# A change to a kernel

A Trainium2 kernel in Tile for eight cores. Each change is traced through the code before it is run; then its result is given, and at the end why.

## The inputs

From the reference program:

~~~python
D_MODEL = 1024
BATCH = 1
SEQ = 256
DEPTH = 2
GRID_W = 64
CTX_LEN = 256
HEAD_DIM = D_MODEL // 16
N_ATT_HEADS = 6
N_ATT_KV = 2
N_NA_HEADS = 4
N_RET_HEADS = 6
ATT_Q = N_ATT_HEADS * HEAD_DIM
ATT_KV = N_ATT_KV * HEAD_DIM
NA_W = N_NA_HEADS * HEAD_DIM
RET_W = N_RET_HEADS * HEAD_DIM
MIX_W = ATT_Q + NA_W + RET_W
IN_COLS = ATT_Q + 2 * ATT_KV + 3 * NA_W + 4 * RET_W
Q_BLOCK = 128
NA_WIN_ROWS = 8
NA_WIN_COLS = 16
RET_CHUNK = 128
ROPE_THETA = 10000.0
N_EXPERTS = 16
N_EXPERT_GROUPS = 4
TOP_GROUPS = 1
TOP_K = 2
D_EXPERT = 512
EPS = 1e-6
NEG_INF = -1e30
kernel_name = 'hybrid_diffusion_trunk'
_drawn_inputs = setup_float32
def setup_float32(seed: int = 0) -> dict:
    key = jax.random.key(0)
    ks = jax.random.split(key, 21)
    nrm = jax.random.normal
    f = jnp.float32
    sd = D_MODEL ** -0.5
    decay_init = jnp.log(2.0 ** (5.0 + jnp.arange(N_RET_HEADS, dtype=f)) - 1.0)
    return {
        'x': nrm(ks[0], (BATCH, SEQ, D_MODEL), f),
        'c': nrm(ks[1], (BATCH, D_MODEL), f),
        'ctx': nrm(ks[2], (BATCH, CTX_LEN, D_MODEL), f),
        'c_ctx': nrm(ks[3], (D_MODEL,), f),
        'w_ada': nrm(ks[4], (DEPTH, D_MODEL, 6 * D_MODEL), f) * (0.5 * sd),
        'b_ada': 0.02 * nrm(ks[5], (DEPTH, 6 * D_MODEL), f),
        'norm1_g': 1.0 + 0.02 * nrm(ks[6], (DEPTH, D_MODEL), f),
        'norm2_g': 1.0 + 0.02 * nrm(ks[7], (DEPTH, D_MODEL), f),
        'w_in': nrm(ks[8], (DEPTH, D_MODEL, IN_COLS), f) * sd,
        'q_norm_g': 1.0 + 0.02 * nrm(ks[9], (DEPTH, HEAD_DIM), f),
        'k_norm_g': 1.0 + 0.02 * nrm(ks[10], (DEPTH, HEAD_DIM), f),
        'na_rpb': 0.1 * nrm(ks[11], (DEPTH, N_NA_HEADS, 2 * NA_WIN_ROWS - 1, 2 * NA_WIN_COLS - 1), f),
        'ret_decay': decay_init[None, None, :] + 0.05 * nrm(ks[12], (DEPTH, 2, N_RET_HEADS), f),
        'mix_g': 1.0 + 0.02 * nrm(ks[13], (DEPTH, MIX_W), f),
        'w_out': nrm(ks[14], (DEPTH, MIX_W, D_MODEL), f) * MIX_W ** -0.5,
        'w_router': nrm(ks[15], (D_MODEL, N_EXPERTS), f) * sd,
        'b_router': 0.01 * nrm(ks[16], (N_EXPERTS,), f),
        'w_exp1': nrm(ks[17], (DEPTH, N_EXPERTS, D_MODEL, D_EXPERT), f) * sd,
        'w_exp3': nrm(ks[18], (DEPTH, N_EXPERTS, D_MODEL, D_EXPERT), f) * sd,
        'w_exp2': nrm(ks[19], (DEPTH, N_EXPERTS, D_EXPERT, D_MODEL), f) * D_EXPERT ** -0.5,
        'final_g': 1.0 + 0.02 * nrm(ks[20], (D_MODEL,), f),
    }
def setup_float32(seed=0):
    import zlib
    import numpy as np
    out = dict(_drawn_inputs(seed))
    spreads = {}
    factors = {'q_norm_g': 8.0, 'k_norm_g': 8.0, 'na_rpb': 2.988, 'mix_g': 2.745, 'final_g': 2.939}
    for name, (base, spread) in spreads.items():
        noise = np.random.default_rng([zlib.crc32(name.encode()), seed]).standard_normal(out[name].shape)
        drawn = base * np.exp(spread * noise) if base else spread * noise
        out[name] = __import__('jax').numpy.asarray(drawn.astype(out[name].dtype))
    for name, factor in factors.items():
        out[name] = (out[name] * factor).astype(out[name].dtype)
    return out
def setup_inputs():
    return {k: jnp.asarray(v).astype(jnp.bfloat16) for k, v in setup_float32(0).items()}
~~~

## The kernel

This version passes the check below. Parts that the changes do not touch are left out, as marked.

~~~python
import contextlib
import numpy as np
import ml_dtypes
from concourse import bass, mybir
from concourse.expressions_rust import smin, smax
F32 = mybir.dt.float32
BF = mybir.dt.bfloat16
FR = mybir.dt.float32r
F16 = mybir.dt.float16
I32 = mybir.dt.int32
AF = mybir.ActivationFunctionType
OP = mybir.AluOpType
AX = mybir.AxisListType
GROUPS = [list(range(8))]
CORES = ("core_a", "core_b", "hbm")
EPS = 1e-6
NEG = -1e30
def input_shard_spec():
    return {
        "mix_g": (None, CORES),
        "w_exp1": (None, CORES, None, None),
        "w_exp3": (None, CORES, None, None),
        "w_exp2": (None, CORES, None, None),
    }
def _consts():
# ... lines 26 to 34 left out
    cs = np.clip(col - 8, 0, 48)
    ok = (col[None] >= cs[:, None]) & (col[None] < cs[:, None] + 16)
    m = np.where(ok, 0.0, NEG).T
    mask = np.tile(m, (2, 1))
    J = np.zeros((128, 8))
    for rho in range(7):
        J[10 - rho, rho] = 1
    E = np.zeros((128, 192))
    for t in range(31):
        E[t, t + 48] = E[32 + t, t + 112] = 1
    iota = np.tile(np.arange(128), (128, 1))
    ums = []
    for T in (64, 32):
        U = np.zeros((128, 128))
# ... lines 49 to 54 left out
    row, colp = np.floor(t / 64), t % 64
    inv = (np.float32(10000.0) ** (-np.arange(16, dtype=np.float32) / 16)).astype(np.float32)
    C = np.zeros((128, 256), np.float32)
    S = np.zeros((128, 256), np.float32)
# ... lines 59 to 63 left out
    cf = np.concatenate([C, S], 1).astype(np.float32)
    p = np.arange(128)[:, None]
    q = np.arange(256)[None]
    df, db, mf, mb = [], [], [], []
    for kc in range(2):
# ... lines 69 to 77 left out
def kernel(tc, ins, outs):
# ... lines 79 to 97 left out
    with es:
        ET = mybir.EngineType
# ... lines 100 to 106 left out
        def ps(tag, shape=(128, 512), dt=F32, bufs=None):
            return pp.tile(list(shape), dt, name=tag, tag=tag, bufs=bufs)
        chain = []
        def bulk(out, in_):
            d = nc.sync.dma_start(out=out, in_=in_)
            if len(chain) >= 2:
                tc.add_manual_dep(d.ins, chain[-2].ins.name,
                                  mybir.DependencyInfo(mybir.DependencyClass.Sync, mybir.DependencyReason.DATA),
                                  reason="paced weight stream")
            chain.append(d)
        def hold_bulk(ins):
            chain.extend([ins, ins])
        r128 = lambda ap: ap.rearrange("(c p) -> c p", p=128)
        rowsA = cp.tile([16, 128], BF, name="rowsA")
        nc.scalar.dma_start(out=rowsA[0:8, :], in_=r128(ins["c"][0, :]))
        nc.sync.dma_start(out=rowsA[8:16, :], in_=r128(ins["c_ctx"][:]))
        cb = cp.tile([128, 1032], BF, name="cb")
# ... lines 124 to 130 left out
        xf = ap_.tile([128, 4, 1024], BF, name="xf", tag="big8a")
        nc.sync.dma_start(out=xf[:, 0:2, :], in_=ins["x"][0, :, :].rearrange("(b p) d -> p b d", p=128))
        nc.sync.dma_start(out=xf[:, 2:4, :], in_=ins["ctx"][0, :, :].rearrange("(b p) d -> p b d", p=128))
        rowsB = cp.tile([64, 128], BF, name="rowsB")
# ... lines 135 to 146 left out
        def load_ada(l, ms):
            if l not in w_ada:
                w_ada[l] = wp.tile([128, 6, 8, 128], BF, name="w_ada", tag="w_ada")
            src = ins["w_ada"][l, :, :].rearrange("(k p) (m c) -> p m k c", p=128, c=1024)
            for m in ms:
                bulk(w_ada[l][:, m, :, :], src[:, m, :, bass.ds(pid * 128, 128)])
        w_in, w_stage, w_out, w1, w3, w2 = [], [], [], [], [], []
        def load_win(l, gate):
            if not gate:
                if l == 0:
                    w_stage.append(ep.tile([128, 4, 8, 128], BF, name="w_stage", tag="H"))
            ws = w_stage[l]
            W = ins["w_in"][l, :, :].rearrange("(k p) c -> p k c", p=128)
# ... lines 160 to 167 left out
        def convert_win(l, parts):
            if len(w_in) == l:
                w_in.append(wp.tile([128, 4, 8, 128], FR, name="w_in", tag="w_in"))
            for i in parts:
                nc.gpsimd.tensor_copy(w_in[l][:, i, :, :], w_stage[l][:, i, :, :])
        def load_wout(l):
            wo = wp.tile([128, 8, 1024], BF, name="w_out", tag="w_out")
            src = ins["w_out"][l, :, :].rearrange("(k p) c -> p k c", p=128)
            for i in range(4):
                bulk(wo[:, 2 * i : 2 * i + 2, :], src[:, 2 * i : 2 * i + 2, :])
            w_out.append(wo)
        def load_experts(l, es_=(0, 1)):
            if 0 in es_:
                w1.append([]); w3.append([]); w2.append([])
            a1, a3, a2 = w1[l], w3[l], w2[l]
            for e in es_:
                for nm, lst, K in (("w_exp1", a1, 8), ("w_exp3", a3, 8), ("w_exp2", a2, 4)):
                    t1 = wp.tile([128, K, 4096 // K], BF, name=f"{nm}_{e}", tag=f"{nm}_{e}")
                    src = ins[nm][l, e, :, :].rearrange("(k p) c -> p k c", p=128)
                    for i in range(2):
                        ks = slice(i * K // 2, (i + 1) * K // 2)
                        bulk(t1[:, ks, :], src[:, ks, :])
                    lst.append(t1)
        load_ada(0, (0, 1))
        load_win(0, False)
        xs = ap_.tile([64, 1024], BF, name="xs", tag="kT")
        nc.sync.dma_start(out=cb[:, 384:1032], in_=cbd[:, 384:1032])
        nc.sync.dma_start(out=xs[0:32, :], in_=ins["x"][0, bass.ds(pid * 32, 32), :])
        nc.sync.dma_start(out=xs[32:64, :], in_=ins["ctx"][0, bass.ds(pid * 32, 32), :])
        load_win(0, True)
        cf = cp.tile([128, 512], F32, name="cf")
        bulk(cf[:], cfd[:, :])
        c16 = cp.tile([128, 3072], F16, name="c16")
# ... lines 201 to 204 left out
        rd_bf = cp.tile([128, 2, 2, 2], BF, name="rd_bf")
# ... lines 206 to 209 left out
        rpb_sb = cp.tile([15, 2, 2, 64], BF, name="rpb_sb")
# ... lines 211 to 216 left out
        wr_bf = cp.tile([128, 8, 16], BF, name="wr_bf")
        br_bf = cp.tile([64, 16], BF, name="br_bf")
        def load_router():
            nc.gpsimd.dma_start(out=wr_bf[:], in_=ins["w_router"][:, :].rearrange("(k p) e -> p k e", p=128))
            nc.gpsimd.dma_start(out=br_bf[:], in_=ins["b_router"][:].unsqueeze(0).broadcast_to([64, 16]))
        nc.scalar.preload_act_table_set("natural_log_exp_and_others")
        epst = cp.tile([128, 3], F32, name="epst")
# ... lines 224 to 226 left out
        fr_c = cp.tile([128, 640], FR, name="fr_c")
        onesf = cp.tile([128, 128], F32, name="onesf")
        nc.vector.memset(onesf[:], 1.0 / 1024)
        ones_bf = cp.tile([128, 128], BF, name="ones_bf")
        nc.vector.memset(ones_bf[:], 1.0)
        wn_f = ap_.tile([128, 2, 128], F32, name="wn_f", tag="rot1")
# ... lines 233 to 241 left out
        vpad = ap_.tile([128, 4, 2, 128], FR, name="vpad")
        wr = cp.tile([128, 8, 16], F32, name="wr")
        br = cp.tile([64, 16], F32, name="br")
        mods = {}
        cols = cp.tile([128, 80], F32, name="cols")
        s4 = cp.tile([128, 8, 4], BF, name="s4")
        def mod_matmul(l, ms):
            pm = ps("S", (128, len(ms), 4), bufs=2)
            for i, m in enumerate(ms):
                for k in range(8):
                    nc.tensor.matmul(pm[:, i, :], w_ada[l][:, m, k, :], s4[:, k, :], start=(k == 0), stop=(k == 7))
            return pm
        def mod_mine(l, ms, pm):
            n = len(ms)
            b0 = 56 + 6 * l + ms[0]
            mm = mod_tiles[l, ms[0]]
            nc.vector.tensor_reduce(mm[:], pm[:].rearrange("p m (v h) -> p m v h", h=2), axis=AX.X, op=OP.add)
            nc.vector.tensor_add(mm[:], mm[:], cols[:, b0 : b0 + n].unsqueeze(2).broadcast_to([128, n, 2]))
        def mod_alloc(l, ms):
            n = len(ms)
            mod_tiles[l, ms[0]] = cp.tile([128, n, 2], F32, name=f"mod_mine{l}{ms[0]}")
            return cp.tile([128, 8, 2 * n], F32, name=f"mod_all{l}{ms[0]}")
        def mod_send(cc, sem, l, ms, ma):
            mm = mod_tiles[l, ms[0]]
            inc = cc.remote_dma_broadcast_einops(ma[:], mm[:].rearrange("p m v -> p (m v)"), remote_sem=sem, repeat="R p f -> S p R f")
            def wait():
                cc.wait_inc(sem, inc, acquire=[ma[:]])
                md = mods.setdefault(l, {})
                for i, m in enumerate(ms):
                    md[("sh1", "sc1", "gt1", "sh2", "sc2", "gt2")[m]] = ma[:, :, 2 * i : 2 * i + 2]
            return wait
        xch = contextlib.ExitStack()
        es.enter_context(xch)
        def open_exchange(sems, *bufs):
            xch.close()
            return xch.enter_context(tc.collective(replica_groups=GROUPS, shared_outs=[b[:] for b in bufs], sems=sems))
        mod_tiles = {}
        def mod_coef(l, i):
            cA = cp.tile([128, 8, 2], F32, name=f"coef{l}{i}")
            g = cols[:, 16 + 16 * i + 8 * l : 24 + 16 * i + 8 * l].unsqueeze(2).broadcast_to([128, 8, 2])
            nc.vector.scalar_tensor_tensor(cA[:], mods[l][("sc1", "sc2")[i]], 1.0, g, op0=OP.add, op1=OP.mult)
            mods[l][("A1", "A2")[i]] = cA[:]
        def bc(v, n, sl=slice(0, 8)):
            k = sl.stop - sl.start
            return v[:, sl, 0:n].unsqueeze(3).broadcast_to([128, k, n, 32])
        def tok(t):
            return t.rearrange("p c (v j) -> p c v j", j=32)
        ssq = cp.tile([128, 4], F32, name="ssq")
        rhl = cp.tile([128, 4, 2], F32, name="rhl")
        rb = cp.tile([128, 4], BF, name="rb")
        junk = ap_.tile([128, 2, 1024], BF, name="junk", tag="big8b")
        Dx = ap_.tile([128, 8, 128], BF, name="Dx", tag="gs")
        tmp = cp.tile([128, 2, 8], F32, name="silu_t")
        cv = cols[:, 0:16].rearrange("p (v c) -> p v c", v=2)
        s4v = s4[:].rearrange("p c (v h) -> p v c h", h=2)
        def square_row(b, eng):
            if eng == "act":
                nc.scalar.activation(junk[:, 1, :], xf[:, b, :], AF.Square, accum_out=ssq[:, b : b + 1])
            else:
                nc.vector.scalar_tensor_tensor(junk[:, 0, :], xf[:, b, :], 1.0, xf[:, b, :], op0=OP.mult, op1=OP.mult, accum_out=ssq[:, b : b + 1])
        def rstd_diag(v):
            sl = slice(2 * v, 2 * v + 2)
            nc.scalar.activation(ssq[:, sl], ssq[:, sl], AF.Ln, bias=epst[:, 0:1], scale=1.0 / 1024)
            nc.scalar.activation(ssq[:, sl], ssq[:, sl], AF.Exp, scale=-0.5)
            nc.vector.tensor_copy(rb[:, sl], ssq[:, sl])
            nc.vector.tensor_copy(rhl[:, sl, 0], rb[:, sl])
            nc.vector.tensor_sub(rhl[:, sl, 1], ssq[:, sl], rhl[:, sl, 0])
            nc.vector.tensor_mul(Dx[:, 4 * v : 4 * v + 4, :], ident.unsqueeze(1).broadcast_to([128, 4, 128]),
                                 rhl[:, sl, :].rearrange("p b h -> p (b h)").unsqueeze(2).broadcast_to([128, 4, 128]))
        def warm(n):
            wps = ps("o", (128, 384))
            for _ in range(n):
                nc.tensor.matmul(wps[:], ident, cb[:, 0:384], start=True, stop=True)
        def first_mod():
            pr_a = ps("S", (128, 16), BF, bufs=2)
# ... lines 317 to 321 left out
            square_row(1, "act")
            nc.vector.tensor_scalar(tmp[:], tmp[:], 1.0, None, op0=OP.add)
            nc.vector.reciprocal(tmp[:], tmp[:])
            nc.vector.tensor_mul(tmp[:], tmp[:], cv)
# ... lines 326 to 343 left out
        G0 = ep.tile([128, 8, 2, 8, 32], FR, name="G", tag="G")
        xnT = G0[:].rearrange("p c v r j -> p c v (r j)")
        def normalised(v, p):
            pn = ps("A", (128, 2, 256), bufs=4)
            for i in range(2):
                c = 2 * p + i
                for b in range(2):
                    for h in range(2):
                        nc.tensor.matmul(pn[:, i, b * 128 : b * 128 + 128], xf[:, 2 * v + b, c * 128 : c * 128 + 128],
                                         Dx[:, 4 * v + 2 * b + h, :], start=(i == 0 and b == 0 and h == 0), stop=(h == 1), skip_group_check=True)
            return pn
        pxn = {}
        for p in range(4):
# ... lines 357 to 360 left out
            for c in (2 * p, 2 * p + 1):
                for v in range(2):
# ... lines 363 to 366 left out
                    else:
                        nc.vector.tensor_scalar(xnT[:, c, v, :], i_, a_, b_, op0=OP.mult, op1=OP.add)
        x = sp.tile([128, 8, 64], F32, name="xT")
        pxt = ps("S", (128, 8, 64), BF, bufs=2)
        for c in range(8):
            nc.tensor.transpose(pxt[:, c, :], xs[:, c * 128 : (c + 1) * 128], ident[0:64, 0:64])
        nc.scalar.copy(x[:], pxt[:])
        lg = cp.tile([128, 2, 2, 2], F32, name="lg")
        lt = cp.tile([128, 2, 2, 2], F32, name="lt")
# ... lines 376 to 379 left out
        biasT = [cp.tile([128, 2, 2, 256], BF, name=f"biasT{l}") for l in range(2)]
        def na_rows():
            nc.gpsimd.tensor_copy(rpb_sb[:, :, :, 32:63], rpb_sb[:, :, :, 0:31])
            p1 = ps("A", (63, 4, 8), bufs=4)
            for i in range(4):
                nc.tensor.matmul(p1[:, i, :], rpb_sb[:, i // 2, i % 2, 0:63], Jc, start=True, stop=True)
            s1 = cp.tile([63, 4, 6], BF, name="na_s1")
            nc.vector.tensor_copy(s1[0:32, :, :], p1[0:32, :, 1:7])
            nc.vector.tensor_copy(s1[32:63, :, :], p1[32:63, :, 0:6])
            return s1
        def na_tables(s1):
            for b in range(4):
                pb = ps("A", (128, 16, 4, 8), bufs=4)
                for i in range(16):
                    q = b * 16 + i
                    nc.tensor.matmul(pb[:, i, :, 0:6], Ec[:, 63 - q : 191 - q], s1[:], start=True, stop=True, skip_group_check=True)
                warm(2)
                for l in range(2):
# ... lines 398 to 403 left out
        def ret_table(l):
            M = ap_.tile([128, 4, 2, 256], F32, name="retM", tag="big8a")
            tb = ap_.tile([128, 4, 256], F32, name="ret_tb", tag="big8b")
# ... lines 407 to 417 left out
        def attention(role, l, nv, G, ysend, arm_mod):
# ... lines 419 to 422 left out
            A = lambda shape=(128, 512): ps("A", shape, bufs=4)
            S_ = lambda shape=(128, 512): ps("S", shape, bufs=2)
            if l == 0:
                for h in range(2):
                    pad = vpad[:, :, h, 64 - 64 * h : 128 - 64 * h]
                    nc.gpsimd.tensor_scalar(pad, ident[:, 0:64].unsqueeze(1).broadcast_to([128, 4, 64]), 0.0, 1.0 if soft else 0.0, op0=OP.mult, op1=OP.add)
            if role == "ret":
                M = ret_table(l)
            pq, pk = S_(), S_()
            for c in range(8):
                nc.tensor.matmul(pq[:, 0:nq], wi[:, 0, c, :], hv[:, c, 0:nv, :], start=(c == 0), stop=(c == 7))
                nc.tensor.matmul(pk[:], wi[:, 1, c, :], hv[:, c, :, :], start=(c == 0), stop=(c == 7))
            pv = A((128, 4, 128))
            def vproj(kc):
                v, r0 = divmod(kc, 2)
                for c in range(8):
                    nc.tensor.matmul(pv[:, kc, :], hv[:, c, v, r0 * 128 : r0 * 128 + 128], wi[:, 2, c, :], start=(c == 0), stop=(c == 7))
            def vstore():
                nc.scalar.copy(vpad[:, :, 0, 0:64], pv[:, :, 0:64])
                nc.scalar.copy(vpad[:, :, 1, 64:128], pv[:, :, 64:128])
            qT = ap_.tile([128, 512], FR, name="qT", tag="qT")
            kT = ap_.tile([128, 512], FR, name="kT", tag="kT")
            if role == "att":
                z = [(pq, nq, qT, cols[:, 70 + l : 71 + l]), (pk, 512, kT, cols[:, 72 + l : 73 + l])]
                sqs, rstds, pmss = [], [], []
                for i, (p, w, dst, g) in enumerate(z):
                    sq = ap_.tile([128, 512], FR, name="asq", tag=("asq", "osq")[i])
# ... lines 450 to 452 left out
                for i, (p, w, dst, g) in enumerate(z):
                    pms = A()
                    nc.tensor.matmul(pms[:, 0:w], blk_r, sqs[i][:, 0:w], start=True, stop=True)
                    rstd = ap_.tile([128, 512], F32, name="arstd", tag=("arstd", "big8b")[i])
                    nc.scalar.activation(rstd[:, 0:w], pms[:, 0:w], AF.Ln, bias=epst[:, 0:1])
# ... lines 458 to 461 left out
                qn = ap_.tile([128, 2, 256], FR, name="qn", tag="qn")
                rot = ap_.tile([128, 2, 256], F32, name="rot", tag="gs")
                t1 = ap_.tile([128, 2, 256], F32, name="rot1", tag="big8a")
                prot = A((128, 2, 256))
                for i, (p, w, dst, g) in enumerate(z):
                    nc.vector.scalar_tensor_tensor(qn[:, i, :], p[:, 0:256], g, rstds[i][:, 0:256], op0=OP.mult, op1=OP.mult)
                    nc.tensor.matmul(prot[:, i, :], swap_r, qn[:, i, :], start=(i == 0), stop=True, skip_group_check=True)
                    if w > 256:
                        nc.vector.scalar_tensor_tensor(dst[:, 256:512], p[:, 256:512], g, rstds[i][:, 256:512], op0=OP.mult, op1=OP.mult)
# ... lines 471 to 476 left out
            else:
                nc.scalar.mul(qT[:, 0:nq], pq[:, 0:nq], 0.125)
                if role == "na":
                    nc.scalar.copy(kT[:], pk[:])
                else:
                    nc.vector.tensor_copy(kT[:], pk[:])
                vproj(0)
                if role == "na" and l == 0:
                    s1 = na_rows()
                for kc in range(1, 4):
                    vproj(kc)
                vstore()
                if role == "na" and l == 0:
                    na_tables(s1)
            if role == "ret":
# ... lines 492 to 494 left out
                gs = ap_.tile([128, 512], F32, name="gs", tag="gs")
# ... lines 496 to 499 left out
            def smax_mm(v, h, alloc):
                hp = slice(64 * h, 64 * h + 64)
                tiles = [alloc((128, 2, 256))] if v else [alloc(), alloc()]
                for qc in range(2):
                    q0 = v * 256 + qc * 128
                    if v:
                        nc.tensor.matmul(tiles[0][:, qc, :], qT[hp, q0 : q0 + 128], kT[hp, 256:512], start=True, stop=True, skip_group_check=True)
                    elif role == "att":
                        nc.tensor.matmul(tiles[qc][:], qT[hp, q0 : q0 + 128], kT[hp, :], start=True, stop=True)
                    else:
                        t = tiles[qc]
                        nc.tensor.matmul(t[:], qT[hp, q0 : q0 + 128], kT[hp, :], start=True, stop=False, skip_group_check=True)
                        for kc in range(2):
                            nc.tensor.matmul(t[:, kc * 128 : kc * 128 + 128], biasT[l][:, kc, h, qc * 128 : qc * 128 + 128],
                                             ident, start=False, stop=True, skip_group_check=True)
                return tiles
            def smax_red(tiles):
                negm = ap_.tile([128, 2], F32, name="negm", tag="negm", bufs=2)
                if len(tiles) == 1:
                    nc.vector.tensor_reduce(negm[:], tiles[0][:], axis=AX.X, op=OP.max, negate=True)
                else:
                    for qc in range(2):
                        nc.vector.tensor_reduce(negm[:, qc : qc + 1], tiles[qc][:], axis=AX.X, op=OP.max, negate=True)
                D = ap_.tile([128, 2, 128], BF, name="D", tag="D", bufs=4)
                nc.vector.tensor_mul(D[:], ident.unsqueeze(1).broadcast_to([128, 2, 128]), negm[:].unsqueeze(2).broadcast_to([128, 2, 128]))
                return D
            def st_mm(v, h, k2):
                hp = slice(64 * h, 64 * h + 64)
                pT = A((128, 2, 256))
                for i in range(2):
                    kc = k2 + i
                    nc.tensor.matmul(pT[:, i, :], kT[hp, kc * 128 : kc * 128 + 128], qT[hp, v * 256 : v * 256 + 256],
                                     start=i == 0, stop=not soft, skip_group_check=True)
                if role == "na" and v == 0 and k2 == 0:
                    nc.tensor.matmul(pT[:], ident, biasT[l][:, :, h, :], start=False, stop=False, skip_group_check=True)
                return pT
            def weights_(v, h, k2, pT, D):
                P = ap_.tile([128, 2, 256], FR, name="P", tag="P", bufs=3)
                if soft:
                    nc.tensor.matmul(pT[:], ones_bf[:], D[:].rearrange("p a b -> p (a b)").unsqueeze(1).broadcast_to([128, 2, 256]),
                                     start=False, stop=True, skip_group_check=True)
                    nc.scalar.activation(P[:], pT[:], AF.Exp)
                else:
                    mk = k2 if v == 0 else k2 - 2
                    nc.vector.tensor_mul(P[:], pT[:], M[:, mk : mk + 2, h, :])
                return P
            def pv_mm(v, h, k2, P):
                t = po[h] if soft else po[0]
                last = (k2 == 2) and (soft or h == 1)
                for i in range(2):
                    nc.tensor.matmul(t[:, v * 256 : v * 256 + 256], vpad[:, k2 + i, h, :], P[:, i, :],
                                     start=id(t) not in started, stop=last and i == 1, skip_group_check=True)
                    started.add(id(t))
            y = ap_.tile([128, 512], F32, name="y", tag="qn")
            osq = [ap_.tile([128, 2, 256], FR, name="osq", tag=t) for t in ("osq", "asq")]
            r_ = ap_.tile([128, 512], F32, name="hrstd", tag="arstd")
            def norm_sq(v):
                for h in range(len(po)):
                    nc.scalar.activation(osq[v][:, h, :], po[h][:, v * 256 : v * 256 + 256], AF.Square)
            def norm_a(v):
                qs = slice(v * 256, v * 256 + 256)
                pms = A()
                if soft:
                    for h in range(2):
                        nc.tensor.matmul(pms[:, 0:256], wnorm_r[h], osq[v][:, h, :], start=h == 0, stop=h == 1)
                    nc.scalar.activation(r_[:, qs], pms[:, 0:256], AF.Ln)
                else:
                    nc.tensor.matmul(pms[:, 0:256], blk_r, osq[v][:, 0, :], start=True, stop=True)
                    nc.scalar.activation(r_[:, qs], pms[:, 0:256], AF.Ln, bias=epst[:, 0:1])
                nc.scalar.activation(r_[:, qs], r_[:, qs], AF.Exp, scale=-0.5)
            def norm_b(v):
                qs = slice(v * 256, v * 256 + 256)
                g = cols[:, 68 + l : 69 + l]
                if soft:
                    for h in range(2):
                        hp = slice(64 * h, 64 * h + 64)
                        nc.vector.scalar_tensor_tensor(y[hp, qs], po[h][hp, qs], g[hp, :], r_[hp, qs], op0=OP.mult, op1=OP.mult)
                else:
                    nc.vector.tensor_mul(r_[:, qs], r_[:, qs], gs[:, qs])
                    nc.vector.scalar_tensor_tensor(y[:, qs], po[0][:, qs], g, r_[:, qs], op0=OP.mult, op1=OP.mult)
                yv = y[:, qs].rearrange("p (s j) -> p s j", j=32)
                nc.scalar.copy(ysend[:, :, v, 0, :], yv)
                nc.vector.tensor_sub(ysend[:, :, v, 1, :], yv, ysend[:, :, v, 0, :])
            D, T_, P = {}, {}, {}
            if nv == 2:
                if soft:
                    m1_ = [smax_mm(1, h, S_) for h in range(2)]
                    m0_ = smax_mm(0, 0, A)
                    for h in range(2):
                        D[1, h] = smax_red(m1_[h])
                    D[0, 0] = smax_red(m0_)
                for h in range(2):
                    T_[1, h] = st_mm(1, h, 2)
                for h in range(2):
                    P[1, h] = weights_(1, h, 2, T_[1, h], D.get((1, h)))
                if soft:
                    D[0, 1] = smax_red(smax_mm(0, 1, S_))
                for k2 in (0, 2):
                    T_[0, 0, k2] = st_mm(0, 0, k2)
                for h in range(2):
                    pv_mm(1, h, 2, P[1, h])
            else:
                if soft:
                    D[0, 0] = smax_red(smax_mm(0, 0, S_))
                for k2 in (0, 2):
                    T_[0, 0, k2] = st_mm(0, 0, k2)
                if soft:
                    D[0, 1] = smax_red(smax_mm(0, 1, S_))
            for k2 in (0, 2):
                P[0, 0, k2] = weights_(0, 0, k2, T_[0, 0, k2], D.get((0, 0)))
            if nv == 2:
                norm_sq(1)
            for k2 in (0, 2):
                T_[0, 1, k2] = st_mm(0, 1, k2)
            if nv == 2:
                norm_a(1)
            P[0, 1, 0] = weights_(0, 1, 0, T_[0, 1, 0], D.get((0, 1)))
            for k2 in (0, 2):
                pv_mm(0, 0, k2, P[0, 0, k2])
            P[0, 1, 2] = weights_(0, 1, 2, T_[0, 1, 2], D.get((0, 1)))
            for k2 in (0, 2):
                pv_mm(0, 1, k2, P[0, 1, k2])
            if nv == 2:
                norm_b(1)
                arm_mod()
            norm_sq(0)
            norm_a(0)
            norm_b(0)
        msk = {}
        def moe(l, T, H, gr, msend, after_select):
            mask = sp.tile([T, 8, 2], BF, name="mask", tag="mask")
            nc.vector.tensor_scalar(mask[:], gr[:], 0.0, None, op0=OP.is_gt)
            warm(10)
            ppos = ps("l", (128, 9, 2))
            nc.tensor.matmul(ppos[:, 1:9, :], ones_bf[0:T, :], mask[:, 0:1, :].broadcast_to([T, 8, 2]), start=True, stop=False, skip_group_check=True)
            nc.tensor.matmul(ppos[:, 0:8, :], Ums[T], mask[:], start=False, stop=False, skip_group_check=True)
            for R in range(1, 8):
                nc.tensor.matmul(ppos[:, R + 1 : 9, :], ones_bf[0:T, :], mask[:, R : R + 1, :].broadcast_to([T, 8 - R, 2]),
                                 start=False, stop=(R == 7), skip_group_check=True)
            posf = sp.tile([128, 9, 2], F32, name="posf", tag="posf")
            nc.vector.tensor_scalar(posf[:], ppos[:], 512.0, None, op0=OP.add)
            nc.vector.tensor_scalar(posf[:, 8, :], ppos[:, 8, :], 0.0, None, op0=OP.add)
            ghl = sp.tile([T, 8, 2, 2], BF, name="ghl", tag="ghl")
            nc.gpsimd.tensor_copy(ghl[:, :, :, 0], gr[:])
            nc.gpsimd.tensor_sub(ghl[:, :, :, 1], gr[:], ghl[:, :, :, 0])
            cnt = sp.tile([128, 2], I32, name="cnt", tag="cnt")
            msk[l] = (posf, ghl)
            nc.vector.tensor_reduce(cnt[:, 0:1], posf[:, 8, :], axis=AX.X, op=OP.max)
            nc.vector.tensor_scalar(cnt[:, 1:2], cnt[:, 0:1], 65, None, op0=OP.subtract)
            nc.vector.tensor_scalar(cnt[:, 1:2], cnt[:, 1:2], 6, None, op0=OP.arith_shift_right)
            moe_pass(l, T, H, msend, after_select)
            return cnt
        def moe_pass(l, T, H, msend, after_select):
            posf, ghl = msk[l]
            nh = 128 // T
            cq = 8 // nh
            N = 8 * T
            big = ap_.tile([128, 2, 2048], BF, name="selhg", tag="big8a")
            Sel = big[:, 0, :].rearrange("p (r e s) -> p r e s", r=8, e=2)
            hgT = big[:, 1, :].rearrange("p (c e s) -> p c e s", c=8, e=2)
            pos = posf[:, 0:8, :]
            for R in range(8):
                for e in range(2):
                    eng = nc.gpsimd if (2 * R + e) % 8 in (3, 6) else nc.vector
                    eng.tensor_scalar(Sel[:, R, e, :], iota_b, pos[:, R, e : e + 1], None, op0=OP.is_equal)
            warm(4)
            def gather(tiles):
                for ci in range(2):
                    for R in range(8):
                        for q, c0, t in tiles:
                            c = c0 + ci
                            nc.tensor.matmul(t[:, ci, :], H[q * T : q * T + T, R, c * 128 : c * 128 + 128],
                                             Sel[q * T : q * T + T, R, :, :].rearrange("p e s -> p (e s)"),
                                             start=(ci == 0 and R == 0), stop=(R == 7), skip_group_check=True)
                for i, (q, c0, t) in enumerate(tiles):
                    ch = q * cq + c0
                    eng = nc.vector.tensor_copy if i % 2 else nc.scalar.copy
                    eng(hgT[:, ch : ch + 2, :, :].rearrange("p c e s -> p c (e s)"), t[:])
            gt = lambda tag: ps(tag, (128, 2, 256), bufs={"A": 4, "S": 2}[tag])
            if nh == 2:
                for cp in range(2):
                    gather([(0, 2 * cp, gt("A")), (1, 2 * cp, gt("S"))])
            else:
                gather([(0, 0, gt("A")), (1, 0, gt("S")), (2, 0, gt("A")), (3, 0, gt("S"))])
            acts = []
            for e in range(2):
                pf = []
                for w, tag in ((w1, "A"), (w3, "S")):
                    t = ps(tag, (128, 4, 128), bufs={"A": 4, "S": 2}[tag])
                    for hc in range(4):
                        for c in range(8):
                            nc.tensor.matmul(t[:, hc, :], w[l][e][:, c, hc * 128 : hc * 128 + 128], hgT[:, c, e, :], start=(c == 0), stop=(c == 7))
                    pf.append(t)
                s_ = ap_.tile([128, 4, 128], F32, name="s_", tag="P", bufs=3)
                nc.scalar.activation(s_[:], pf[0][:], AF.Silu)
                a_ = ap_.tile([128, 4, 128], BF, name=f"act{e}", tag=("qT", "kT")[e])
                nc.vector.tensor_mul(a_[:], s_[:], pf[1][:])
                acts.append(a_)
            pg = ps("o", (128, 2, 2))
            for e in range(2):
                for R in range(8):
                    nc.tensor.matmul(pg[:, e, :], Sel[0:T, R, e, :], ghl[:, R, e, :], start=(R == 0), stop=(R == 7))
            gcol = sp.tile([128, 2], F32, name="gcol", tag="gcol")
            nc.vector.tensor_reduce(gcol[:], pg[:], axis=AX.X, op=OP.add)
            pst = ps("l", (128, 2, N), BF)
            for e in range(2):
                for R in range(8):
                    nc.tensor.transpose(pst[:, e, R * T : R * T + T], Sel[0:T, R, e, :], ident[0:T, 0:T])
            SelT = ap_.tile([128, 2, N], BF, name="SelT", tag="asq")
            nc.scalar.copy(SelT[:], pst[:])
            y2 = []
            for e in range(2):
                y = ap_.tile([128, 1024], BF, name=f"y2_{e}", tag=("arstd", "qn")[e])
                for hf in range(2):
                    py = ps("A", bufs=4)
                    for hc in range(4):
                        nc.tensor.matmul(py[:], acts[e][:, hc, :], w2[l][e][:, hc, hf * 512 : hf * 512 + 512], start=(hc == 0), stop=(hc == 3))
                    if hf:
                        nc.vector.tensor_scalar(y[:, 512:1024], py[:], gcol[:, e : e + 1], None, op0=OP.mult)
                    else:
                        nc.scalar.activation(y[:, 0:512], py[:], AF.Copy, scale=gcol[:, e : e + 1])
                y2.append(y)
            after_select()
            for d in range(8):
                po2 = ps("A", bufs=4)
                for e in range(2):
                    nc.tensor.matmul(po2[:, 0:N], y2[e][:, d * 128 : d * 128 + 128], SelT[:, e, :], start=(e == 0), stop=(e == 1))
                o_ = msend[:, d // 4, :, (d % 4) * T : (d % 4) * T + T]
                i_ = po2[:, 0:N].rearrange("p (s t) -> p s t", t=T)
                if d % 2:
                    nc.vector.tensor_copy(o_, i_)
                else:
                    nc.scalar.copy(o_, i_)
        def moe_over(l, T, H, msend):
            posf, ghl = msk[l]
            nh = 128 // T
            F = 1024 // nh
            N = 8 * T
            pos = posf[:, 0:8, :]
            nc.vector.tensor_scalar(pos, pos, -64.0, None, op0=OP.add)
            big = ap_.tile([128, 4, 1024], BF, name="selo", tag="big8a")
            Sel = big[:, 0, :].rearrange("p (r s) -> p r s", r=8)
            hg, hgT, y = big[:, 1, :], big[:, 2, :].rearrange("p (c s) -> p c s", c=8), big[:, 3, :]
            A = lambda shape=(128, 512), dt=F32: ps("A", shape, dt, bufs=4)
            S_ = lambda shape=(128, 512), dt=F32: ps("S", shape, dt, bufs=2)
            halves = (slice(0, 64), slice(64, 128))
            for R in range(8):
                for e in range(2):
                    nc.vector.tensor_scalar(Sel[:, R, halves[e]], iota_b[:, 0:64], pos[:, R, e : e + 1], None, op0=OP.is_equal)
            pgt = [A() for _ in range(2)]
            for R in range(8):
                for q in range(nh):
                    f = q * F
                    nc.tensor.matmul(pgt[f // 512][:, f % 512 : f % 512 + F], Sel[q * T : q * T + T, R, :], H[q * T : q * T + T, R, :],
                                     start=(R == 0 and f % 512 == 0), stop=(R == 7), skip_group_check=True)
            nc.vector.tensor_copy(hg[:, 0:512], pgt[0][:])
            nc.scalar.copy(hg[:, 512:1024], pgt[1][:])
            pt = S_((128, 8, 128), BF)
            for c in range(8):
                nc.tensor.transpose(pt[:, c, :], hg[:, c * 128 : c * 128 + 128], ident)
            nc.scalar.copy(hgT, pt[:])
            s_ = ap_.tile([128, 512], F32, name="so", tag="P", bufs=3)
            a_ = ap_.tile([128, 512], BF, name="acto", tag="qT")
            for e in range(2):
                p1, p3 = A(), S_()
                for t, w in ((p1, w1), (p3, w3)):
                    for c in range(8):
                        nc.tensor.matmul(t[:], hgT[:, c, :], w[l][e][:, c, :], start=(c == 0), stop=(c == 7))
                hp = halves[e]
                nc.scalar.activation(s_[hp, :], p1[hp, :], AF.Silu)
                nc.vector.tensor_mul(a_[hp, :], s_[hp, :], p3[hp, :])
            pat = A((128, 4, 128), BF)
            for hc in range(4):
                nc.tensor.transpose(pat[:, hc, :], a_[:, hc * 128 : hc * 128 + 128], ident)
            aT = ap_.tile([128, 4, 128], BF, name="actoT", tag="kT")
            nc.scalar.copy(aT[:], pat[:])
            pg = ps("o", (128, 2, 2))
            pst = ps("l", (128, N), BF)
            for R in range(8):
                nc.tensor.matmul(pg[:].rearrange("p e h -> p (e h)"), Sel[0:T, R, :], ghl[:, R, :, :].rearrange("p e h -> p (e h)"), start=(R == 0), stop=(R == 7))
                nc.tensor.transpose(pst[:, R * T : R * T + T], Sel[0:T, R, :], ident[0:T, 0:T])
            gcol = sp.tile([128, 2], F32, name="gcol", tag="gcol")
            nc.vector.tensor_reduce(gcol[:], pg[:], axis=AX.X, op=OP.add)
            SelT = ap_.tile([128, N], BF, name="SelTo", tag="asq")
            nc.scalar.copy(SelT[:], pst[:])
            for e in range(2):
                hp = halves[e]
                for hf in range(2):
                    py = A()
                    for hc in range(4):
                        nc.tensor.matmul(py[:], aT[:, hc, :], w2[l][e][:, hc, hf * 512 : hf * 512 + 512], start=(hc == 0), stop=(hc == 3))
                    nc.vector.tensor_scalar(y[hp, hf * 512 : hf * 512 + 512], py[hp, :], gcol[hp, e : e + 1], None, op0=OP.mult)
            for d in range(8):
                po2 = A()
                nc.tensor.matmul(po2[:, 0:N], y[:, d * 128 : d * 128 + 128], SelT[:], start=True, stop=True)
                o_ = msend[:, d // 4, :, (d % 4) * T : (d % 4) * T + T]
                nc.vector.tensor_add(o_, po2[:, 0:N].rearrange("p (s t) -> p s t", t=T), o_)
        for l in range(2):
            nv = 2 if l == 0 else 1
            T = 32 * nv
            md = mods[l]
            if l == 0:
                G = G0
            else:
                hm = sp.tile([128, 8, 64], FR, name="hm", tag="hm")
                xa1 = sp.tile([128, 8, 64], F32, name="xa1", tag="xa")
                sq1 = sp.tile([128, 8, 64], FR, name="sq1", tag="sq")
                for b in range(2):
                    sl = slice(4 * b, 4 * b + 4)
                    nc.scalar.activation(sq1[:, sl, :], x[:, sl, :], AF.Square)
                    nc.vector.tensor_mul(tok(xa1[:, sl, :]), tok(x[:, sl, :]), bc(md["A1"], 2, sl))
                pr = ps("S", (128, 64), bufs=2)
                for c in range(8):
                    nc.tensor.matmul(pr[:], ones1024_r, sq1[:, c, :], start=(c == 0), stop=(c == 7))
                rs = sp.tile([128, 64], F32, name="rs", tag="rs")
                nc.scalar.activation(rs[:], pr[:], AF.Ln, bias=epst[:, 0:1])
                nc.scalar.activation(rs[:], rs[:], AF.Exp, scale=-0.5)
                for b in range(2):
                    sl = slice(4 * b, 4 * b + 4)
                    nc.vector.tensor_mul(xa1[:, sl, :], xa1[:, sl, :], rs[:].unsqueeze(1).broadcast_to([128, 4, 64]))
                    nc.vector.tensor_add(tok(hm[:, sl, :]), tok(xa1[:, sl, :]), bc(md["sh1"], 2, sl))
                warm(14)
                for p in range(4):
                    sl = slice(2 * p, 2 * p + 2)
                    inc = cc.remote_dma_broadcast_einops(G[:, sl, :, :, :].rearrange("p c v r j -> p (c v) r j"),
                                                         hm[:, sl, :].rearrange("p c (v j) -> p (c v) j", j=32),
                                                         remote_sem=cc.sems[p], repeat="R p m j -> S p m R j")
                for p in range(4):
                    cc.wait_inc(cc.sems[p], inc, acquire=[G[:, 2 * p : 2 * p + 2, :, :, :]])
                hold_bulk(cc.last_trigger)
                load_experts(1)
            ysend = ep.tile([128, 8, nv, 2, 32], BF, name="ysend", tag="ysend")
            def arm_mod():
                if l == 0:
                    mod_mine(0, (2, 3, 4, 5), mod_matmul(0, (2, 3, 4, 5)))
            def arms():
                run = lambda role: attention(role, l, nv, G, ysend[:], arm_mod)
                if l == 0:
                    with tc.If(na > 0) as c1:
# ... lines 839 to 852 left out
            if l == 0:
                ma = mod_alloc(0, (2, 3, 4, 5))
                yr = ep.tile([128, 8, nv, 2, 32], BF, name="yr", tag="yr")
# ... lines 856 to 866 left out
            shb = sp.tile([128, 8, T], F32, name="shb", tag="shb")
            nc.gpsimd.tensor_copy(tok(shb[:]), bc(mods[l]["sh2"], nv))
            H = ep.tile([128, 8, 8 * T], BF, name="H", tag="H")
            gr = ep.tile([T, 8, 2], F32, name="gr", tag="gr")
            if l == 0:
                shared = ep.tile([128, 2, 4096], BF, name="wst_mr", tag="G")
# ... lines 873 to 876 left out
            else:
                mr = ep.tile([128, 2, 8, 4 * T], BF, name="mr", tag="G")
                fr = wp.tile([32, 8, 1024], BF, name="fr", tag="w_in")
# ... lines 880 to 885 left out
            x1 = sp.tile([128, 8, T], F32, name="x1", tag=f"x1_{l}")
            xa = sp.tile([128, 8, T], F32, name="xa", tag="xa")
            sq = sp.tile([128, 8, T], FR, name="sq", tag="sq")
            for b in range(2):
                pw = ps("A", (128, 4, T), bufs=4)
                for m in range(4):
                    d = b * 4 + m
                    for r in range(8):
                        for hl in range(2):
                            nc.tensor.matmul(pw[:, m, :], w_out[l][:, r, d * 128 : d * 128 + 128], yr[:, r, :, hl, :],
                                             start=(r == 0 and hl == 0), stop=(r == 7 and hl == 1))
                sl = slice(b * 4, b * 4 + 4)
                ta = sp.tile([128, 4, T], F32, name="ta", tag="ta", bufs=2)
# ... lines 899 to 905 left out
            lgc = sp.tile([T, 16], F32, name="lgc", tag="lgc")
# ... lines 907 to 910 left out
            rs = sp.tile([128, T], F32, name="rs", tag="rs")
# ... lines 912 to 916 left out
            prt = ps("o", (T, 1))
            nc.tensor.matmul(prt[:], rs[0:1, :], onesf[0:1, 0:1], start=True, stop=True)
            nh = 128 // T
            cq = 8 // nh
            hb = sp.tile([128, cq, nh, T], BF, name="hb", tag="hb")
            xh = sp.tile([128, 8, T], F32, name="xh", tag="hm")
            nc.vector.tensor_mul(xh[:], xa[:], rs[:].unsqueeze(1).broadcast_to([128, 8, T]))
            for q in range(nh):
                sl = slice(q * cq, q * cq + cq)
                nc.vector.tensor_add(hb[:, :, q, :].rearrange("p c (v j) -> p c v j", j=32), tok(xh[:, sl, :]), bc(md["sh2"], nv, sl))
            pth = ps("A", (128, cq, 128), BF, bufs=4)
            for c in range(cq):
                nc.tensor.transpose(pth[:, c, :], hb[:, c, :, :].rearrange("p q t -> p (q t)"), ident)
            h2b = ep.tile([128, cq * 128], BF, name="h2b", tag="ysend")
            nc.scalar.copy(h2b[:], pth[:].rearrange("p c d -> p (c d)"))
            inc = cc.remote_dma_broadcast_einops(H[:], h2b[:], remote_sem=cc.sems[0], repeat="R p f -> S p R f")
            cc.wait_inc(cc.sems[0], inc, acquire=[H[:]])
            rt = lambda nm, shp: sp.tile(shp, F32, name=nm, tag=nm)
            rst = rt("rst", [T, 1])
            nc.vector.tensor_scalar(rst[:], prt[:], 1024.0, None, op0=OP.mult)
            lgt = rt("lgt", [T, 16]); nm = rt("nm", [T, 1]); e = rt("e", [T, 4, 4]); eq = rt("eq", [T, 4, 4])
            m1 = rt("m1", [T, 4]); m2 = rt("m2", [T, 4]); gsc = rt("gsc", [T, 4]); gmx = rt("gmx", [T, 1])
            nc.vector.scalar_tensor_tensor(lgt[:], plg[:], rst[:], lgc[:], op0=OP.mult, op1=OP.add)
            nc.vector.tensor_reduce(nm[:], lgt[:], axis=AX.X, op=OP.max, negate=True)
            nc.scalar.activation(e[:].rearrange("p a b -> p (a b)"), lgt[:], AF.Exp, bias=nm[:])
            nc.scalar.preload_act_table_set("silu_and_others")
            nc.vector.tensor_reduce(m1[:], e[:], axis=AX.X, op=OP.max)
            nc.vector.tensor_tensor(eq[:], e[:], m1[:].unsqueeze(2).broadcast_to([T, 4, 4]), op=OP.is_ge)
            nc.vector.scalar_tensor_tensor(eq[:], eq[:], -4.0, e[:], op0=OP.mult, op1=OP.add)
            nc.vector.tensor_reduce(m2[:], eq[:], axis=AX.X, op=OP.max)
            nc.vector.tensor_add(gsc[:], m1[:], m2[:])
# ... lines 948 to 952 left out
            gsend = ep.tile([T, 8, 2], F32, name="gsend", tag="gsend")
# ... lines 954 to 956 left out
            if l == 0:
                hold_bulk(cc.last_trigger)
                load_win(1, False)
                load_win(1, True)
                load_ada(1, range(6))
                load_wout(1)
            msend = ap_.tile([128, 2, 8, 4 * T], BF, name="msend", tag="big8b")
            def prepare_next():
                if l == 0:
                    convert_win(1, range(4))
                    mod_mine(1, range(6), mod_matmul(1, range(6)))
                    mod_send(cc, cc.sems[4], 1, tuple(range(6)), ma)()
# ... lines 969 to 972 left out
            with tc.If(nc.values_load(cnt[0:1, 0:1], min_val=0, max_val=512) > 128):
                nc.vector.tensor_scalar(msk[l][0][:, 0:8, :], msk[l][0][:, 0:8, :], -64.0, None, op0=OP.add)
                with tc.For_i(0, nc.values_load(cnt[0:1, 1:2], min_val=0, max_val=6), 1):
                    moe_over(l, T, H, msend)
# ... lines 977 to 980 left out
            if l == 0:
                G = ep.tile([128, 8, 2, 8, 32], FR, name="G", tag="G")
                yr = ep.tile([128, 8, 1, 2, 32], BF, name="yr", tag="yr")
                cc = open_exchange(5, G, yr)
            nc.scalar.preload_act_table_set("natural_log_exp_and_others")
            xn = sp.tile([128, 8, T], F32, name="xn", tag=f"xn{l}")
            for b in range(2):
                pm_ = ps("A", (128, 4, T), bufs=4)
# ... lines 989 to 991 left out
                tb = sp.tile([128, 4, T], F32, name="tb", tag="ta", bufs=2)
# ... lines 993 to 995 left out
        sqf = sp.tile([128, 8, 32], FR, name="sqf", tag="sq")
        fo = sp.tile([128, 8, 32], F32, name="fo", tag="xa")
# ... lines 998 to 1004 left out
        rs = sp.tile([128, 32], F32, name="rsf", tag="rs")
        nc.scalar.activation(rs[:], pr[:], AF.Ln, bias=epst[:, 0:1])
        nc.scalar.activation(rs[:], rs[:], AF.Exp, scale=-0.5)
        fob = sp.tile([128, 8, 32], BF, name="fob")
# ... lines 1009 to 1012 left out
        fs = ep.tile([32, 1024], BF, name="fs")
# ... lines 1014 to 1019 left out
~~~

## The check

Each version is built for the chip and then run in the instruction-level simulator with its race detector on. The run must end, and the outputs must be finite and agree with the reference within bounds. A version can fail by a data race, a semaphore race, a deadlock, NaN or inf, wrong values, a read of memory that it has not written, or a refusal by the build. The simulator fills memory that was never written with NaN and refuses most reads of bytes that still belong to an earlier tile. Tile gives a tile its slot at its first write; tiles of one tag take their slots in the order in which the code first writes them, while other ready work may be reordered; a deadlock over slots is found when the kernel is built.

## Change 1, to the kernel above

~~~diff
--- before.py
+++ after.py
@@ -637,8 +637,8 @@
                 nc.tensor.matmul(ppos[:, R + 1 : 9, :], ones_bf[0:T, :], mask[:, R : R + 1, :].broadcast_to([T, 8 - R, 2]),
                                  start=False, stop=(R == 7), skip_group_check=True)
             posf = sp.tile([128, 9, 2], F32, name="posf", tag="posf")
-            nc.vector.tensor_scalar(posf[:], ppos[:], 512.0, None, op0=OP.add)
-            nc.vector.tensor_scalar(posf[:, 8, :], ppos[:, 8, :], 0.0, None, op0=OP.add)
+            nc.vector.tensor_scalar(posf[:], ppos[:], 576.0, None, op0=OP.add)
+            nc.vector.tensor_scalar(posf[:, 8, :], ppos[:, 8, :], 64.0, None, op0=OP.add)
             ghl = sp.tile([T, 8, 2, 2], BF, name="ghl", tag="ghl")
             nc.gpsimd.tensor_copy(ghl[:, :, :, 0], gr[:])
             nc.gpsimd.tensor_sub(ghl[:, :, :, 1], gr[:], ghl[:, :, :, 0])
~~~

### Trace

1. The hunk alters two immediates in `moe`.
   - `posf[:]` becomes `ppos + 576` instead of `+ 512`. It is [128, 9, 2] F32, read from the PSUM tile of tag "l".
   - `posf[:, 8, :]` becomes `ppos + 64` instead of `+ 0`.
   - Shapes, tags, banks and semaphores stay. Downstream readers are `cnt`, `Sel` in `moe_pass`, the `tc.If(... > 128)`, the `For_i` bound and `moe_over`.

2. Meaning of `posf`. Columns 0..7 receive counts of earlier ranks plus `Ums[T]` times `mask`; column 8 receives only the `ones_bf` terms, the total count n. The body of U is partly left out. The `+ 512.0` of the printed code fits a selected token at prefix − 512 and an unselected one at its prefix. On that reading a selected token now holds prefix + 64 and an unselected one at least 576. All are integers exact in F32.

3. Is `moe_pass` still consistent? `Sel` compares `iota_b` (0..127) with `pos`. Prefix 0 falls in slot 64 and prefix 63 in slot 127; prefix 64 gives 128 and is not selected. Slots 0..63 have all-zero columns, so `hgT` is zero there, Silu of 0 times 0 is 0, and `gcol` is 0. Every byte of `Sel` is still written, because `is_equal` writes zeros too. Capacity has halved, with no stale bytes and no NaN.

4. Does the overflow path begin at the right token? `cnt[:, 0:1]` is max n + 64, so `> 128` means n > 64. Inside the If, `-64.0` leaves prefix. The first `moe_over` subtracts 64 again, giving prefix − 64, compared with 0..63: prefixes 64..127. This is exactly where step 3 stopped. The second trip takes 128..191.

5. Trip count: (n + 64 − 65) >> 6 = (n − 1) >> 6. n = 65 gives 1, n = 128 gives 1, n = 129 gives 2, n = 512 gives 7. Coverage is exact. For an expert with the smaller count, the extra windows are merely empty.

6. Do unselected tokens slide into the window? After k trips they hold at least 576 − 64(k + 1); k = 7 gives 64, outside 0..63. The declared bounds `max_val=512` and `max_val=6` would break only for n > 448 of 512 tokens. Two choices among 16 experts average 64 at l = 0 and 32 at l = 1, so such a count is remote for these drawn weights. A negative `cnt[:, 1:2]` at small n is not loaded, since that load sits inside the If.

7. The path now runs: at l = 0 the mean is 64, so some expert almost certainly exceeds it. `moe_over` at T = 64: nh = 2, F = 512, N = 512. `Sel` is [128, 8, 128], expert 0 in slots 0..63 and expert 1 in 64..127, both halves written. `pgt[q]` receives rows q·64.. of `H`, one bank each, started at R = 0. `hg` columns are features in order q·512 + c, matching `ch = q * cq + c`.

8. Expert part. Both halves of `s_` and `a_` are written before the `pat` transposes. `pg` gives four columns per slot; `gcol[hp, e]` takes the right gate. `y[hp, ...]` is filled for both e and both hf before `po2`. `tensor_add(o_, po2, o_)` adds to `msend`, already written for all d by `moe_pass`. One PSUM input per Vector instruction is legal. The extra bf16 rounding of `msend` is small.

9. Slots: `selo` reuses "big8a", whose last reads are the `Sel` transposes and gate matmuls. `so`, `acto`, `actoT` and `SelTo` take tags whose holders ended in `moe_pass`. These instructions were already built; only their execution count changes.

10. l = 1, T = 32: nh = 4, F = 256. q = 0 and 1 both write `pgt[0]`, from rows 0..31 and 32..63. Do these conflict? The Trainium skill's PSUM page says writes from different row tiles into one bank can collide. The columns are disjoint, and q = 1 starts on cleared bits, so values in issue order are right: `start=(R == 0 and f % 512 == 0)` clears the bank once. The hazard stays open for silicon; it needs n > 64 where the mean is 32, and both writes sit on one queue. It is possible, not certain.

11. Weighing: offset, count, threshold and trip count move together by 64, so the change halves the first pass and exercises the overflow. The riskiest new access is `tensor_add(o_, ..., o_)` on `msend`, closed by the copies over all eight d in `moe_pass`. The remaining risks are the shared bank at l = 1 and the unseen lines around the If. The forecast is a pass, with a bank conflict as the main alternative.

Verdict before the run: it passes the check (chance of passing: 76 in 100).

### Result

The version failed with a data race.

~~~text
concourse.bass_interp.WorkerRaceCondition: Worker process crashed during simulation: 7 (exit code 1)
Worker 7 raised bass_rust.PsumBankConflict: PSUM bank conflict (core 6): PE WRITE(A_3234) and the earlier PE WRITE(A_3234) both use PSUM bank 3, partitions 0-31, and nothing orders them: the earlier instruction is PE instruction #2487 and engine PE is only synchronized with PE instructions through #2485. PSUM collision: two Tensor Engine matmuls from different row tiles (stationary operands at SBUF partitions 0 and 32, tiling mode 32x128) write the same PSUM bank quadrant (partitions 0-127 and 0-127) without ordering. The PE array runs different row tiles of one tiling mode concurrently; on tr [cut]
Prior Instruction I-3236 :  PE Matmult out=[dt.float32@A_3234_set:[[512, 128], [1, 256]]] in=[dt.bfloat16@H_2584_set:[[2048, 32], [1, 256]], dt.bfloat16@selo_3217_set:[[4096, 32], [1, 128]]] start_tensor_calc=True stop_tensor_calc=False tile_size=(32, 128) tile_position=(0, 0) ldweights=False  layer=timed_kernel
Current Instruction I-3237 :  PE Matmult out=[dt.float32@A_3234_set+256:[[512, 128], [1, 256]]] in=[dt.bfloat16@H_2584_set+65536:[[2048, 32], [1, 256]], dt.bfloat16@selo_3217_set+131072:[[4096, 32], [1, 128]]] start_tensor_calc=False stop_tensor_calc=False tile_size=(32, 128) tile_position=(32, 0) ldweights=False  layer=timed_kernel
Prior Instruction Traceback:
File "kernel.py", line 976, in kernel
moe_over(l, T, H, msend)
File "kernel.py", line 753, in moe_over
nc.tensor.matmul(pgt[f // 512][:, f % 512 : f % 512 + F], Sel[q * T : q * T + T, R, :], H[q * T : q * T + T, R, :],
~~~

## Trying a fix

Step 10 found this fault. In the message, `[1, 256]` is F at T = 32. Stationary partitions 0 and 32 are q = 0 and 1, both in `A_3234`, at columns 0 and 256. The run shows n > 64 does occur. Each row tile needs its own bank.

~~~diff
--- before.py
+++ after.py
@@ -747,12 +747,12 @@
                 for e in range(2):
                     nc.vector.tensor_scalar(Sel[:, R, halves[e]], iota_b[:, 0:64], pos[:, R, e : e + 1], None, op0=OP.is_equal)
-            pgt = [A() for _ in range(2)]
+            pgt = [(A, S_)[q % 2]() for q in range(nh)]
             for R in range(8):
                 for q in range(nh):
-                    f = q * F
-                    nc.tensor.matmul(pgt[f // 512][:, f % 512 : f % 512 + F], Sel[q * T : q * T + T, R, :], H[q * T : q * T + T, R, :],
-                                     start=(R == 0 and f % 512 == 0), stop=(R == 7), skip_group_check=True)
-            nc.vector.tensor_copy(hg[:, 0:512], pgt[0][:])
-            nc.scalar.copy(hg[:, 512:1024], pgt[1][:])
+                    nc.tensor.matmul(pgt[q][:, 0:F], Sel[q * T : q * T + T, R, :], H[q * T : q * T + T, R, :],
+                                     start=(R == 0), stop=(R == 7), skip_group_check=True)
+            for q in range(nh):
+                eng = nc.scalar.copy if q % 2 else nc.vector.tensor_copy
+                eng(hg[:, q * F : q * F + F], pgt[q][:, 0:F])
             pt = S_((128, 8, 128), BF)
             for c in range(8):
~~~

Every q now owns a bank, so one bank receives one row tile, and each group starts at its own R = 0. The copies keep feature order q * F. At T = 32 two "A" and two "S" slots are live, as in `gather`; `pt` and `p1` can wait for the copies. The remaining risks are a later fault in the l = 1 overflow that this stop hid, or the bf16 rounding of `msend`; a pass is likely. Chance of passing: 88 in 100.

The patched version passed the check.

The patched version passed, so the run bears out that the overflow gives correct values once each q has its own bank. It was not run on a chip. The patch cures the fault and gives up no part of the change. At `nh = 4` it holds two more PSUM tiles at once; `pt` reads `hg`, which needs all the copies anyway. The printed code shows no other place to mend for this fault.

## Why change 1 failed

Two matmuls from different row tiles of one tiling mode need explicit ordering to write one bank quadrant, and queue order does not supply it. The Trainium skill's PSUM page measures status 1004 for such pairs from four fp32 columns, so the fault is real on a chip too. The passing kernel held the same pair, but its threshold needed n > 128, which no core can have met at `l = 1`.

The trace in hindsight. Step 10 found the very pair and then discounted it, and step 11 kept it only as the main alternative to a pass. "both writes sit on one queue" was offered as mitigation, although the page that the step cites says row tiles of one mode collide despite coming from the one engine. "The hazard stays open for silicon" also overlooked that the check runs with a race detector, which reports such a pair when it executes.

The other error is the weight put on "where the mean is 32". A mean bounds nothing: at `l = 1` 256 tokens can choose an expert, `cnt` takes the max of a core's two experts, and eight cores each test it. One count above 64 is enough, while the change lowered the threshold from 128 to 64.

Step 9's "only their execution count changes" is true, but that is where the danger lay, since the detector judges only what runs. Step 11 named `tensor_add` on `msend` the riskiest new access, although the pair from step 10 was the riskier one. `gather` in `moe_pass` shows the contrast: each q has its own PSUM tile there, and the patched version does the same.

The counts in steps 3 to 6 recount correctly. The bounds that step 6 puts at n > 448 are not touched by the patch, and the results shown say nothing of that case.

To carry over. When a change makes a rarely taken block run more often, check that block as new code at every shape it can take. In particular, matmuls from different row tiles of one tiling mode that would write the same PSUM bank quadrant need separate banks or an explicit order between them, and neither queue order nor an average load closes that.
